# A change to a kernel

A Trainium2 kernel in raw Bass. Each change is traced through the code before it is run; then its result is given, and at the end why.

## The inputs

From the reference program:

~~~python
D_MODEL = 1024
BATCH = 1
SEQ = 512
DEPTH = 2
N_MIXERS = 2
MIX_WIDTH = D_MODEL
X_WIDTH = D_MODEL // 4
N_X_HEADS = 4
X_HEAD_DIM = X_WIDTH // N_X_HEADS
SEQ_MIX_WIDTH = MIX_WIDTH - X_WIDTH
LIN_HEAD_DIM = 128
N_LIN_HEADS = SEQ_MIX_WIDTH // LIN_HEAD_DIM
CONV_WIDTH = 4
CHUNK = 64
SB_HEAD_DIM = 64
N_SB_HEADS = SEQ_MIX_WIDTH // SB_HEAD_DIM
SB_BLOCK = 128
N_MEM = 256
D_FF = 4 * D_MODEL
EPS = 1e-6
N_A_LAYERS = (DEPTH + 1) // 2
N_B_LAYERS = DEPTH // 2
IN_A = 4 * SEQ_MIX_WIDTH + 2 * N_LIN_HEADS + X_WIDTH
IN_B = 3 * SEQ_MIX_WIDTH + X_WIDTH
DEPTH_2 = 1
MEM_LEN = 256
POOL_WIDTH = D_MODEL // 2
POOL_WINDOWS = (2, 4, 8, 16)
POOL_GROUPS = len(POOL_WINDOWS)
POOL_GROUP_WIDTH = POOL_WIDTH // POOL_GROUPS
DIFF_HEADS = 4
DIFF_HEAD_DIM = 64
DIFF_V_DIM = 2 * DIFF_HEAD_DIM
Q_WIDTH = DIFF_HEADS * 2 * DIFF_HEAD_DIM
ATTN_WIDTH = DIFF_HEADS * DIFF_V_DIM
MIX_WIDTH_2 = POOL_WIDTH + ATTN_WIDTH
Q_BLOCK = 128
ROPE_THETA = 10000.0
CROSS_HEADS = 4
NORM_EPS = 1e-6
def setup_inputs(seed=0):
    out = dict(first_inputs(seed))
    for name, value in second_inputs(seed + 1).items():
        if name != "x":
            out[name + "_2"] = value
    return out
def setup_inputs(seed=0):
    import zlib
    import numpy as np
    out = dict(_drawn_inputs(seed))
    spreads = {}
    factors = {'mem_norm': 3.485,
     'dt_bias_a': 8.0,
     'g_mix_2': 8.0,
     'pool_scale_2': 8.0,
     'lambda_q1_2': 8.0,
     'lambda_k1_2': 8.0,
     'lambda_q2_2': 4.113,
     'lambda_k2_2': 8.0,
     'g_subln_2': 34.511,
     'g_cross_2': 8.0,
     'g_mem_2': 8.0,
     'g_mlp_2': 16.411,
     'g_final_2': 8.03}
    for name, (base, spread) in spreads.items():
        noise = np.random.default_rng([zlib.crc32(name.encode()), seed]).standard_normal(out[name].shape)
        drawn = base * np.exp(spread * noise) if base else spread * noise
        out[name] = jnp.asarray(drawn.astype(out[name].dtype))
    for name, factor in factors.items():
        out[name] = (out[name] * factor).astype(out[name].dtype)
    return out
~~~

## The kernel

This version passes the check below. Parts that the changes do not touch are left out, as marked.

~~~python
import numpy as np
import concourse.bass as bass
from concourse import mybir
from contextlib import ExitStack
F32 = mybir.dt.float32
F32R = mybir.dt.float32r
ALU = mybir.AluOpType
ACT = mybir.ActivationFunctionType
AX = mybir.AxisListType
P = 128
S = 512
D = 1024
KD = D // P
NB = S // P
# ... lines 15 to 23 left out
PHASES = [
    ("A.mem", 2, "act"), ("B.mem", 2, "act"),
    ("A.qkv", 9, "dve"), ("A.memq", 1, "dve"), ("A.bg", 1, "dve"), ("A.gate", 3, "dve"),
# ... lines 27 to 44 left out
PARAMS = [("mem_norm", KD), ("pre_mix0", KD), ("pre_mix1", KD), ("post_mix0", KD), ("post_mix1", KD),
          ("pre_mlp0", KD), ("pre_mlp1", KD), ("post_mlp0", KD), ("post_mlp1", KD),
          ("g_mix", KD), ("g_cross", KD), ("g_mem", KD), ("g_mlp", KD), ("g_final", KD),
          ("conv", 18 * 4), ("a_log", 24), ("dt", 24), ("onorm", 1), ("pool_scale", 4), ("g_subln", 1),
# ... lines 49 to 54 left out
CONSTS = [("ident", P), ("tri_le", P), ("strict", P), ("cap", P), ("neg_tri", P), ("neg_ones", P), ("ones", P),
          ("level", 7 * P), ("causal_add", P), ("swap", P)]
# ... lines 57 to 60 left out
NCON = _at
SB_OFF = [0, 512, 1024, 896]
SB_WID = [512, 384, 256, 128]
SB_ALL = 1280
DF_OFF = [896, 1024, 512, 0]
# ... lines 66 to 72 stand in the diff
ma_pt ma_ri ma_s ma_tr mem2_in mem_in0 mem_in1 mem_in2 mem_in3 mixed o_mm ob_mm late_in ors ort osq oss out_dma
out_ready ow par_in gains_in pool_mm pool_s pool_z qd rcnt_in rk rope_cos rope_done rope_in
df_b rows_in rows_tr rq rs rsc rv sb_a sb_az sb_cap sb_e sb_l sb_m sb_o sb_rc sb_sp sb_half sb_t sb_u sb_z
# ... lines 76 to 80 left out
def program(nc, ws, xt_in, memt_in, memt2_in, par_in, con_in, rope_in, rcnt_in, out):
    ctx = ExitStack()
    with ctx:
        def sb(name, shape, dt=F32, scope=ctx, align=32):
            return scope.enter_context(nc.sbuf_tensor(name, shape, dt, align_bytes=align))
        sems = {}
# ... lines 87 to 125 left out
        PS = ctx.enter_context(nc.psum_tensor("PS", [P, 8, 512], F32))
        PSF = PS[:, :, :].rearrange("p b n -> p (b n)")
        def con(name, width=P):
            return CON[:, CCOL[name]:CCOL[name] + width]
# ... lines 130 to 177 left out
        with ExitStack() as sc:
            QC = sb("QC", [P, 4, S], scope=sc)
            KC = sb("KC", [P, 4, S], scope=sc)
# ... lines 181 to 183 left out
            COSIN = sb("COSIN", [P, 2, S], scope=sc)
            PA = sb("PA", [P, 2, 16 + S], scope=sc)
            LAM = sb("LAM", [P, 8], scope=sc)
# ... lines 187 to 192 stand in the diff
            CV = sb("CV", [P, MB, D], scope=sc)
        YF = Y[:, :, :].rearrange("p k n -> p (k n)")
        CONV_IN = [YF[:, 0:515], YF[:, 520:1035]]
# ... lines 196 to 238 left out
        def four(ap):
            return ap.unsqueeze(1).to_broadcast([P, NB, 64])
# ... lines 241 to 246 left out
        def bc_blocks(ap):
            return ap.unsqueeze(1).to_broadcast([P, NB, P])
        def per_block(ap):
            return ap.unsqueeze(2).to_broadcast([P, NB, P])
# ... lines 251 to 273 left out
        def score_at(c, b):
            return DF_OFF[b] + (0 if c == 0 else 256 if b == 1 else 1536)
# ... lines 276 to 308 left out
        def _(sp):
# ... lines 310 to 316 left out
            sp.dma_start(CON[:, :], con_in).then_inc(sems["const_in"], 16)
# ... lines 318 to 333 left out
        def _(pool):
            pool.memset(EPST[:, :], EPS).then_inc(sems["eps"], 1)
            pool.memset(ONE1[:, :], 1.0).then_inc(sems["eps"], 1)
            for e in range(2):
                pool.memset(CONV_IN[e][:, 0:3], 0.0).then_inc(sems["cb_zero"], 1)
            def sum_squares(name, n=S):
                base = SQ_BASE[name]
                a0 = ADD_BASE[SUMS.index(name)]
                for k in range(1, ADDS[SUMS.index(name)] + 1):
                    pool.wait_ge(sems["sq"], base + k + 1)
                    if k == 1:
                        if a0:
                            pool.wait_ge(sems["ss"], SUMS.index(name))
                        pool.tensor_tensor(SQA[:, 0:n], SQ[:, base % 4, 0:n], SQ[:, (base + 1) % 4, 0:n],
                                           ALU.add).then_inc(sems["sqa"], 1)
                    else:
                        pool.wait_ge(sems["sqa"], a0 + k - 1)
                        pool.tensor_tensor(SQA[:, 0:n], SQA[:, 0:n], SQ[:, (base + k) % 4, 0:n],
                                           ALU.add).then_inc(sems["sqa"], 1)
# ... lines 353 to 377 left out
            pool.wait_ge(sems["const_in"], 16)
            pool.wait_ge(sems["ss"], sums_done("A.in"))
            for o in (0, 64):
                lv = con("level", 7 * P)[o:o + 64].rearrange("p (l n) -> p l n", l=7)
                pool.tensor_copy(LEVELS[o:o + 64], lv[:, 0:6, o:o + 64]).then_inc(sems["eps"], 1)
                pool.tensor_copy(IDC[o:o + 64], con("ident")[o:o + 64, o:o + 64]).then_inc(sems["eps"], 1)
            pool.wait_ge(sems["eps"], 6)
            def level_masks(g):
                for lv in range(6):
                    for e in range(3):
# ... lines 388 to 393 left out
                        pool.tensor_tensor(chunks(BT[e][lv % 2]), chunks(LTC[e]), four(LEVELS[:, lv, :]), ALU.mult)\
                            .then_inc(sems["bt"], 1)
# ... lines 396 to 432 left out
            for r in range(KEY_UNITS):
                keys = CK[:, 2 * r:2 * r + 2, :]
                pool.tensor_tensor(keys, keys, RS2[:, :].unsqueeze(1).to_broadcast([P, 2, MEM]), ALU.mult).then_inc(sems["ck"], 1)
# ... lines 436 to 439 left out
        def _(pe):
            I_ = con("ident")
            def mm(o, l, r, start, stop, **kw):
                return pe.matmul(o, l, r, start=start, stop=stop, **kw)
            def sum_tokens(name, nt=NB):
# ... lines 445 to 453 left out
                for b in range(nt):
                    last = mm(PS[:, 4, b:b + 1], blk(SQA[:, :], b), con("ones")[:, 0:1], b == 0, alone,
                              skip_group_check=True)
                if not alone:
                    pe.wait_ge(sems["sq"], m + 1)
                    for b in range(nt):
                        last = mm(PS[:, 4, b:b + 1], blk(SQ[:, m % 4, :], b), con("ones")[:, 0:1], False, True,
                                  skip_group_check=True)
                last.then_inc(sems["ss"], 1)
            def spread_tokens(name, nt=NB):
# ... lines 464 to 466 left out
                last.then_inc(sems["bc"], 1)
# ... lines 468 to 613 left out
            def memory_beside(a, q, k, v, places, ready):
                sbank, tbank = MEM_BANKS[a]
                def scores(i):
                    h, half = i // 2, i % 2
                    if i:
                        pe.wait_ge(sems["ma_exp"], 2 * (8 * a + i))
                    else:
                        ready()
                    for b in range(2):
                        last = mm(PS[:, sbank, b * MEM:(b + 1) * MEM], blk(q(h), 2 * half + b), k(h), True, True)
                    last.then_inc(sems["ma_s"], 1)
# ... lines 625 to 649 left out
            def cross_attention(q, k, v):
                chunks = 2
                def scores(h):
                    e = h % 2
                    if h != 1:
                        pe.wait_ge(sems["emptied_dve"], emptied("dve", R0["C.cq"] + (2 if h == 0 else 3), 1))
                    if h >= 2:
                        pe.wait_ge(sems["ma_exp"], 4 * (8 + h - 1))
                    for b in range(NB):
                        for c in range(chunks):
                            last = mm(PSF[:, (4 * e) * 512 + b * MEM:(4 * e) * 512 + (b + 1) * MEM], blk(q(h, c), b), k(h, c),
                                      c == 0, c == chunks - 1)
                    last.then_inc(sems["ma_s"], 1)
# ... lines 663 to 743 left out
            def delta_net():
# ... lines 745 to 790 left out
                def invert(g, between):
                    for lv in range(6):
                        for e in range(3):
                            pe.wait_ge(sems["bt"], 18 * g + 3 * lv + e + 1)
# ... lines 795 to 800 left out
                        for e in range(3):
                            pe.wait_ge(sems["lv_yc"], 18 * g + 3 * lv + e - 2)
                            if lv == 1:
                                pe.wait_ge(sems["at"], 3 * g + e + 1)
# ... lines 805 to 909 left out
                pe.wait_ge(sems["late_in"], 2)
# ... lines 911 to 918 left out
            def norm_sums(g, bank):
                pe.wait_ge(sems["osq"], 3 * g + 6)
                for e in range(3):
                    for b in range(NB):
                        last = mm(PS[:, bank, NB * e + b:NB * e + b + 64], blk(KDC[e], b), con("ones")[:, 0:64], True, True)
                last.then_inc(sems["oss"], 1)
            def norm_rows(n, bank):
                pe.wait_ge(sems["ors"], n // 3 + 1)
                for b in range(NB):
                    c = NB * (n % 3) + b
                    last = mm(PS[:, bank, b * P:(b + 1) * P], NRM[:, 1, c:c + 1].to_broadcast([P, P]), I_, True, True)
# ... lines 930 to 937 left out
            def stick_block(n, h, i, count=1):
                o = SB_BASE[n % 2] + sb_at(h, i)
                return PSF[:, o:o + count * P]
            def stick_scores(n):
# ... lines 942 to 946 left out
                for x, h, i in ((0, 0, 4), (1, 1, 0), (2, 0, 0), (3, 1, 1), (4, 0, 1), (5, 1, 2), (6, 0, 2), (7, 1, 3),
# ... lines 948 to 952 left out
                    last = mm(stick_block(n, h, i), KB[hs, g, j * P:(j + 1) * P], QB[hs, g, t * P:(t + 1) * P], x < 3, False,
                              skip_group_check=True)
# ... lines 955 to 957 left out
            def stick_breaking():
                def tails(n):
                    e, c = n % 2, n % 2
                    pe.wait_ge(sems["sb_t"], n + 1)
                    for h in range(2):
                        if c == 0:
                            mm(stick_block(n, h, 0, 2), con("neg_ones"), TAIL[:, e, 256 * h:256 * h + 256], False, False,
                               skip_group_check=True)
                            mm(stick_block(n, h, 2), con("neg_ones"), SP[e][:, sb_at(h, 3):sb_at(h, 3) + P], False, False, skip_group_check=True)
                        else:
                            mm(stick_block(n, h, 0), con("neg_ones"), TAIL[:, e, 256 * h:256 * h + P], False, False,
                               skip_group_check=True)
                            mm(stick_block(n, h, 1, 2), con("neg_ones"), diagonals(SP[e])[:, h, :, :], False, False,
                               skip_group_check=True)
                    for o, w in ((0, 512), (512, 512), (1024, 256)):
                        last = mm(PSF[:, SB_BASE[e] + o:SB_BASE[e] + o + w], con("neg_tri"), SP[e][:, o:o + w], False, True,
                                  skip_group_check=True)
                    last.then_inc(sems["sb_rc"], 1)
                def apply(n):
# ... lines 977 to 980 left out
                    for i, (t, j) in enumerate(SB_BLOCKS[c]):
                        for h in range(2):
                            last = mm(PS[64 * h:64 * h + 64, SB_OUT[g % 2], t * P:(t + 1) * P], VB[:, g, j, 64 * h:64 * h + 64],
                                      AW[e][:, sb_at(h, i):sb_at(h, i) + P], i == 0 and c == 0, j == t, skip_group_check=True)
                    last.then_inc(sems["sb_o"], 1)
                stick_scores(1)
                for n in range(12):
                    tails(n)
                    if n:
                        apply(n - 1)
                    if n + 2 < 12:
# ... lines 992 to 1007 stand in the diff
                        pe.wait_ge(sems["mixed"], g - 1)
                    mm(PS[:, 6 + g % 2, :], par("w_pool", g * P, P), UT[:, g, 16:16 + S], True, True).then_inc(sems["pool_mm"], 1)
                def memory_part(r, t):
                    u = R0["C.mem"] + r
                    s, c = u % 2, slice(t * P, (t + 1) * P)
                    out = PS[:, 5, t * UC:(t + 1) * UC]
                    if t == 0:
                        pe.wait_ge(sems["lo"], u + 1)
                        if r:
                            pe.wait_ge(sems["emptied_act"], emptied("act", u - 1, 1))
                    for k in range(KD):
                        if r == t == 0:
                            pe.wait_ge(sems["hl"], split_done("mem2", k))
                        mm(out, MH2[:, k, c], WH[s][:, k, :], k == 0, False)
                        mm(out, ML2[:, k, c], WH[s][:, k, :], False, False)
                        last = mm(out, MH2[:, k, c], WL[s][:, k, :], False, k == KD - 1)
                    last.then_inc(sems["tile"], 1)
                def turn(h, r):
                    n = 3 * h + r
                    if n:
                        pe.wait_ge(sems["df_at"], n)
# ... lines 1029 to 1033 left out
                def apply(h, r):
                    pe.wait_ge(sems["df_at"], 3 * h + r + 1)
                    if h and r == 0:
                        pe.wait_ge(sems["df_sq"], h)
                    for j in ((0,), (1, 3), (2,))[r]:
                        last = mm(PS[:, 6, j * P:S], VC[:, h, j, :], DAT[:, SB_OFF[j]:SB_OFF[j] + SB_WID[j]], r == 0, r == 2,
                                  skip_group_check=True)
                    if r == 2:
                        last.then_inc(sems["df_o"], 1)
                pe.wait_ge(sems["rope_done"], 8)
# ... lines 1044 to 1070 stand in the diff
                    for j in range(2):
                        bank = PS[:, 2 * (u % 2) + j, :]
                        wh, wl = WH[u % 2][:, k, j * P:(j + 1) * P], WL[u % 2][:, k, j * P:(j + 1) * P]
                        mm(bank, wh, HH[:, k, :], k == 0, False)
# ... lines 1075 to 1078 left out
                def head_sums(h):
                    pe.wait_ge(sems["df_sq"], h + 1)
                    for b in range(NB):
                        last = mm(PS[:, 7, NB * h + b:NB * h + b + 64], blk(SQ[:, h, :], b), con("ones")[:, 0:64], True, True)
                    if h == 3:
                        last.then_inc(sems["df_ss"], 1)
                def head_factors(h):
                    for b in range(NB):
                        last = mm(PS[:, 4 + h, b * P:(b + 1) * P], COEF[:, NB * h + b:NB * h + b + 1].to_broadcast([P, P]),
                                  I_, True, True)
                    last.then_inc(sems["df_bc"], 1)
                pe.wait_ge(sems["emptied_act"], emptied("act", R0["C.mem"] + 3, 1))
                pe.wait_ge(sems["df_at"], 12)
# ... lines 1092 to 1119 left out
            pe.wait_ge(sems["const_in"], 16)
# ... lines 1121 to 1125 left out
            projection("A.bg")
            pe.wait_ge(sems["kv_t"], 2)
            def beside_gate(n):
                for t in (2 * n, 2 * n + 1):
# ... lines 1130 to 1132 left out
                    for b in range(NB):
                        c = NB * t + b if t < 6 else 256 + NB * (t - 6) + b
                        last = mm(PS[:, 6, c:c + 64], blk(SQ[:, t % 4, :], b), con("ones")[:, 0:64], True, True)
                    last.then_inc(sems["l2ss"], 1)
                if n == 0:
                    pe.wait_ge(sems["emptied_dve"], emptied("dve", R0["A.bg"], 1))
                    for b in range(NB):
                        last = pe.transpose(PS[:, 5, b * 12:(b + 1) * 12], blk(BGT[0:12, :], b), I_[0:12, 0:12])
                    last.then_inc(sems["bg_tr"], 1)
                if n == 3:
                    mm(PS[:, 5, 64:88], con("tri_le"), SC[:, :, 0, :], True, True)
                    mm(PS[:, 5, 96:120], con("ones"), SC[:, :, 0, :], True, True).then_inc(sems["gc_mm"], 1)
# ... lines 1145 to 1197 left out
        def _(act):
            def A(o, i, f, **kw):
                return act.activation(o, i, f, **kw)
            def split_hi(u, i=None, step=0):
# ... lines 1202 to 1205 left out
                A(WH[s][:, :, :], STG[s][:, :, :], ACT.Copy).then_inc(sems["hi"], 1)
            def split_hi_half(u, half):
# ... lines 1208 to 1212 left out
                A(WH[s][:, ks, :], STG[s][:, ks, :], ACT.Copy).then_inc(sems["hi" if half else "hi0"], 1)
# ... lines 1214 to 1220 left out
            def operand(q, sums, src, gain, ready, used=None, hh=HH, n=S, k0=0, k1=KD):
                if used is not None:
                    act.wait_ge(sems["tile"], 2 * used)
                for k in range(k0, k1):
                    ready(k)
                    A(hh[:, k, 0:n], src[:, k, 0:n], ACT.Copy, scale=par(gain, k)).then_inc(sems["hh"], 1)
# ... lines 1227 to 1230 left out
            def factor(name):
                act.wait_ge(sems["bc"], bcast_done(name))
                A(RS[:, :], PS[:, 4, :], ACT.Copy).then_inc(sems["rs"], 1)
            def units(name, norm=None, evac=None, behind=None, post=None):
                def fn(u, i, step):
                    first = u == R0[name] and i is None
                    if post and u == R0[name] + NU[name] - 1:
# ... lines 1238 to 1244 left out
                        A(Y[:, KD - 1, :], bank, ACT.Copy).then_inc(sems["emptied_act"], 1)
# ... lines 1246 to 1261 left out
            def memory_unit(u, dst, norm=None):
# ... lines 1263 to 1266 left out
                for t in range(MB):
                    act.wait_ge(sems["tile"], 2 * u + t + 1)
                    A(dst(t), PS[:, 2 * (u % 2) + t, 0:UC], ACT.Copy, scale=RSC[:, t:t + 1]).then_inc(sems["emptied_act"], 1)
# ... lines 1270 to 1314 left out
            def key_weights(r):
                act.wait_ge(sems["keys_in"], 16 * (r + 1))
                A(KEY_WH[:, :, :], KEY_STG[r % 2][:, :, :], ACT.Copy).then_inc(sems["key_hi"], 1)
            def key_operand(L):
                def fn(r):
                    if r == 1:
                        act.wait_ge(sems["keys_x"], 16 * (L + 1))
                        for k in range(KD):
                            A(KXH[:, k, :], KEY_X[:, k, :], ACT.Copy, scale=par("g_mem", k)).then_inc(sems["key_hi"], 1)
                        key_weights(2 * L)
                return fn
            def key_tiles(r):
                act.wait_ge(sems["key_mm"], r + 1)
                A(CK[:, KEY_AT[r]:KEY_AT[r] + 2, :].rearrange("p f n -> p (f n)"), PS[:, 7, :], ACT.Copy).then_inc(sems["ck"], 1)
            def out_tile(name, sums):
                def evac(u, i, step, j):
# ... lines 1331 to 1334 left out
                    A(Y[:, k, :], bank, ACT.Copy).then_inc(sems["emptied_act"], 1)
# ... lines 1336 to 1397 left out
            def delta_net():
# ... lines 1399 to 1403 left out
                            act.wait_ge(sems["at"], n - 2)
# ... lines 1405 to 1421 left out
                def last_level(g):
# ... lines 1423 to 1425 left out
                    for e in range(3):
                        n = 3 * g + e
                        act.wait_ge(sems["lv_p"], 18 * g + 15 + e + 1)
                        A(off_corner(QKV[:, 6 + n, :]), chunks(PS[0:64, e, 0:256]), ACT.Copy, scale=-1.0).then_inc(sems["xf"], 1)
                def solved(g):
                    for e in range(3):
                        n = 3 * g + e
                        act.wait_ge(sems["u_mm"], 2 * n + 1)
                        A(QKV[:, 12 + n, :], PS[:, e, :], ACT.Copy).then_inc(sems["u_sb"], 1)
                def outputs():
                    for e in range(3):
                        act.wait_ge(sems["o_mm"], e + 1)
                        A(QKV[:, e, :], PS[:, 5 + e, :], ACT.Copy).then_inc(sems["osq"], 1)
# ... lines 1439 to 1448 left out
                A(RQK[:, 6:12, :].rearrange("p t b -> p (t b)"), SMALL[:, 6, :], ACT.Sqrt).then_inc(sems["late_in"], 1)
# ... lines 1450 to 1484 left out
            def stick_size(n):
# ... lines 1486 to 1489 left out
                A(SP[e], PSF[:, SB_BASE[e]:SB_BASE[e] + SB_ALL], ACT.Abs).then_inc(sems["sb_az"], 1)
# ... lines 1491 to 1496 left out
            def stick_breaking():
# ... lines 1498 to 1500 left out
                for n in range(12):
# ... lines 1502 to 1505 left out
                    A(AW[e], PSF[:, SB_BASE[e]:SB_BASE[e] + SB_ALL], ACT.Exp).then_inc(sems["sb_a"], 1)
# ... lines 1507 to 1518 left out
            def pair_out(g):
                act.wait_ge(sems["sb_o"], 2 * g + 2)
                A(HH[:, g, :], PS[:, SB_OUT[g % 2], :], ACT.Copy).then_inc(sems["hh"], 1)
            def values(name, dst):
                def fn(r):
                    for j in range(2):
                        t = 2 * r + j
                        act.wait_ge(sems["vtr"], VIDX[name] + t + 1)
                        A(dst[:, t, :, :].rearrange("p b n -> p (b n)"), PS[:, 5 + t % 2, :], ACT.Copy).then_inc(sems["vrow"], 1)
# ... lines 1528 to 1541 left out
            for k in range(0, KD, 2):
                act.wait_ge(sems[f"first{k // 2}"], 16)
                A(WH[0][:, k:k + 2, :], STG[0][:, k:k + 2, :], ACT.Copy).then_inc(sems["hi"] if k == KD - 2 else sems["hi0"], 1)
                act.wait_ge(sems[f"mem_in{k // 2}"], 16)
                for kk in (k, k + 1):
                    A(MH[:, kk, :], MX[:, kk, :], ACT.Copy, scale=par("mem_norm", kk)).then_inc(sems["hh"], 1)
# ... lines 1548 to 1550 left out
            def stream_hi(k0, k1):
                act.wait_ge(sems[f"x_in{k0 // 4}"], 16)
                for k in range(k0, k1):
                    A(HH[:, k, :], XT[:, k, :], ACT.Copy, scale=par("pre_mix0", k)).then_inc(sems["hh"], 1)
# ... lines 1555 to 1573 left out
            A(KT_MEM[0][:, :, :].rearrange("p f n -> p (f n)"), PS[:, 5, :], ACT.Copy).then_inc(sems["kv_t"], 1)
# ... lines 1575 to 1579 left out
            A(KT_MEM[1][:, :, :].rearrange("p f n -> p (f n)"), PS[:, 6, :], ACT.Copy).then_inc(sems["kv_t"], 1)
            act.wait_ge(sems["par_in"], 16)
            def conv_tile(u, i, step, j):
# ... lines 1583 to 1587 left out
                A(CONV_ACC[j], CONV_IN[j][:, 0:S], ACT.Copy, scale=w).then_inc(sems["conv0"], 1)
                if j:
                    for jj in range(2):
                        tt = 2 * (u - R0["A.qkv"]) + jj
                        act.wait_ge(sems["conv"], lin(3 * (tt - jj) + 5 + jj, 6 * step, i))
# ... lines 1593 to 1604 left out
            def decays_1():
                act.wait_ge(sems["bg"], 1)
# ... lines 1607 to 1612 left out
            def decays_2():
# ... lines 1614 to 1617 left out
                A(SC[:, :, 4, :], gc.rearrange("p (h b) -> p h b", b=NB), ACT.Copy, scale=-1.0).then_inc(sems["sc_act"], 1)
                A(row_in(0), twice, ACT.Copy).then_inc(sems["rows_in"], 1)
# ... lines 1620 to 1627 left out
            def beside_memory(i):
# ... lines 1629 to 1644 left out
                elif i == 6:
                    act.wait_ge(sems["rows_tr"], 1)
                    A(ROWS_HI.bitcast(F32R), PS[0:64, 5, P:4 * P], ACT.Copy).then_inc(sems["sc_act"], 1)
# ... lines 1648 to 1657 left out
            A(LATE[:, :], con("causal_add"), ACT.Copy).then_inc(sems["late_in"], 1)
            A(IDENT4[:, :].rearrange("p (b n) -> p b n", b=NB), bc_blocks(con("ident")), ACT.Copy).then_inc(sems["late_in"], 1)
# ... lines 1660 to 1669 left out
            def value_tiles(r, j):
                u = R0["B.v"] + r
                act.wait_ge(sems["tile"], 2 * u + j + 1)
                for t in (2 * j, 2 * j + 1):
                    last = A(VB[:, 2 * r:2 * r + 2, t, :],
                             PS[:, value_bank(2 * r + j), (t % 2) * UC:(t % 2 + 1) * UC].rearrange("p (a n) -> p a n", a=2),
                             ACT.Copy, scale=RSC[:, t:t + 1])
# ... lines 1677 to 1701 left out
            units("B.out", evac=out_tile("B.out", "B.post"), post="B.post", behind=key_operand(1))
            operand("B.mlp", "B.mlp", XT, "pre_mlp1", lambda k: x_new("B.post", k), used=R0["B.mlp"])
            key_tiles(2)
# ... lines 1705 to 1710 stand in the diff
            def gate_sig(u, i, step, j):
                k = 2 * (u - R0["C.gate"]) + j
                act.wait_ge(sems["emptied_dve"], emptied("dve", u, j))
# ... lines 1714 to 1717 left out
            def memory_norm(r):
                if r == 1:
                    root("mem2", MB)
                elif r == 2:
                    act.wait_ge(sems["bc"], bcast_done("mem2"))
                    A(RS2[:, :], PS[:, 4, 0:MEM], ACT.Copy).then_inc(sems["rs"], 1)
            units("C.gate", evac=gate_sig, behind=memory_norm)
            act.wait_ge(sems["lam"], 2)
            A(LAM[:, 2:4], LAM[:, 0:2], ACT.Exp).then_inc(sems["lam_act"], 1)
            act.wait_ge(sems["tile"], 2 * R0["C.mem"])
# ... lines 1728 to 1740 stand in the diff
            def turned_weights(h, r):
                act.wait_ge(sems["df_tr"], 3 * h + r + 1)
                if h and r == 0:
                    act.wait_ge(sems["df_o"], h)
                n = SB_ALL - 1024 if r == 2 else 512
                A(DAT[:, 512 * r:512 * r + n], PS[:, 7, 0:n], ACT.Copy).then_inc(sems["df_at"], 1)
            def memory_values(r):
                act.wait_ge(sems["tile"], 2 * (R0["C.mem"] + r) + 2)
                act.wait_ge(sems["rsc"], sums_done("mem2"))
                for t in range(MB):
                    A(CV[:, t, UC * r:UC * (r + 1)], PS[:, 5, t * UC:(t + 1) * UC], ACT.Copy, scale=RSC[:, t:t + 1])\
# ... lines 1752 to 1769 stand in the diff
                A(SQ[:, h, :], PS[:, 6, :], ACT.Square).then_inc(sems["df_sq"], 1)
            split_hi(R0["C.out"] + 1)
            act.wait_ge(sems["df_w"], 2)
            A(RMSD, RMSD, ACT.Sqrt, scale=1.0 / P, bias=EPST[:, 0:1]).then_inc(sems["df_rt"], 1)
            for h in range(4):
                act.wait_ge(sems["df_g"], 2 * h + 2)
# ... lines 1776 to 1793 left out
        def _(dve):
            def stt(o, a, s_, b, op0, op1):
                return dve.scalar_tensor_tensor(out=o, in0=a, scalar=s_, in1=b, op0=op0, op1=op1)
            def tt(o, a, b, op):
                return dve.tensor_tensor(o, a, b, op)
# ... lines 1799 to 1836 left out
            def add_to(dst, name):
                def evac(u, i, step, j):
                    k = 2 * (u - R0[name]) + j
                    tt(dst[:, k, :], dst[:, k, :], PS[:, 2 * (u % 2) + j, :], ALU.add).then_inc(sems["emptied_dve"], 1)
                return evac
            def mlp(L):
# ... lines 1843 to 1856 left out
                def down(u, i, step, t, j):
                    dve.wait_ge(sems["tile"], lin(2 * u + j + 1, 2 * step, i))
                    tt(dst[:, t, :], dst[:, t, :], PS[:, 2 * (u % 2) + j, :], ALU.add).then_inc(sems["emptied_dve"], 1)
# ... lines 1860 to 1902 left out
            def post_and_operand(post, gain, q, gain_in):
                invert(post)
                dve.wait_ge(sems["bc"], bcast_done(post))
# ... lines 1906 to 1914 left out
                for k in range(KD):
                    dve.wait_ge(sems["y_scaled"], n + k + 1)
                    tt(XT[:, k, :], XT[:, k, :], PS[:, 5 + k % 2, :], ALU.add).then_inc(sems["x_new"], 1)
# ... lines 1918 to 1929 left out
            def half_normalise(a, i):
# ... lines 1931 to 1935 left out
                tt(p, p, MST[:, e, 3, 0:2].unsqueeze(2).to_broadcast([P, 2, MEM]), ALU.mult).then_inc(sems["ma_p"], 1)
# ... lines 1937 to 1940 left out
            def cross_attention(scale):
                def top(h):
# ... lines 1943 to 1945 left out
                    dve.tensor_reduce(MST[:, e, 0, :], PSF[:, 2048 * e:2048 * e + 1024].rearrange("p (b m) -> p b m", b=NB),
                                      AX.X, ALU.max).then_inc(sems["ma_max"], 1)
                    dve.wait_ge(sems["ma_max"], n + 1)
                    dve.tensor_scalar(MST[:, e, 1, :], MST[:, e, 0, :], -scale, None, ALU.mult).then_inc(sems["ma_nm"], 1)
                def normalise(h):
# ... lines 1951 to 1956 left out
                    tt(p, p, MST[:, e, 3, :].unsqueeze(2).to_broadcast([P, NB, MEM]), ALU.mult).then_inc(sems["ma_p"], 1)
# ... lines 1958 to 1969 left out
            def delta_net():
                def prepare(g):
# ... lines 1972 to 1983 left out
                    for e in range(3):
                        n = 3 * g + e
                        dve.wait_ge(sems["kq_mm"], 2 * n + 2)
                        tt(AT[e], PS[:, e, :], DT[e], ALU.mult).then_inc(sems["at"], 1)
# ... lines 1988 to 2014 left out
                def norm_sums(g, bank):
                    dve.wait_ge(sems["oss"], g + 1)
                    tt(NRM[:, 0, :].rearrange("p (h b) -> p h b", b=NB), PS[:, bank, 0:12].rearrange("p (h b) -> p h b", b=NB),
                       SC[:, 3 * g:3 * g + 3, 3, :], ALU.add).then_inc(sems["ow"], 1)
# ... lines 2019 to 2053 left out
                dve.wait_ge(sems["late_in"], 3)
# ... lines 2055 to 2096 left out
            def stick_breaking():
                def softplus(n):
                    e, c = n % 2, n % 2
                    dve.wait_ge(sems["sb_l"], n + 1)
                    stt(SP[e], PSF[:, SB_BASE[e]:SB_BASE[e] + SB_ALL], 0.0, SP[e], ALU.max, ALU.add).then_inc(sems["sb_sp"], 1)
# ... lines 2102 to 2107 left out
                    if c == 0:
                        tt(tail[:, :, 1, :], five[:, :, 2, :], d[:, :, 0, :], ALU.add).then_inc(sems["sb_u"], 1)
                        dve.wait_ge(sems["sb_u"], n // 2 + 1)
                        tt(tail[:, :, 0, :], five[:, :, 1, :], tail[:, :, 1, :], ALU.add).then_inc(sems["sb_t"], 1)
                    else:
                        tt(tail[:, :, 0, :], five[:, :, 1, :], d[:, :, 0, :], ALU.add).then_inc(sems["sb_t"], 1)
# ... lines 2114 to 2155 left out
            dve.wait_ge(sems["const_in"], 16)
            dve.wait_ge(sems["par_in"], 16)
            dve.wait_ge(sems["cb_zero"], 2)
            def conv_tile(u, i, step, j):
                r = u - R0["A.qkv"]
                if r:
                    dve.wait_ge(sems["conv"], lin(6 * r - 1 + j, 6 * step, i))
                tt(CONV_IN[j][:, 3:3 + S], PS[:, 2 * (u % 2) + j, :], RS[:, :], ALU.mult).then_inc(sems["emptied_dve"], 1)
                if j:
                    for tap in range(1, 4):
                        for jj in range(2):
                            tj = 2 * (u - R0["A.qkv"]) + jj
                            if tap == 1:
                                dve.wait_ge(sems["conv0"], lin(tj + 1, 2 * step, i))
                            else:
                                dve.wait_ge(sems["conv"], lin(6 * (tj // 2) + 2 * (tap - 2) + jj + 1, 6 * step, i))
                            c = PCOL["conv"] + 4 * tj + tap
                            w = PAR[:, c:c + 1] if i is None else PAR[:, bass.ds(i * (8 * step) + c, 1)]
                            stt(CONV_ACC[jj], CONV_IN[jj][:, tap:tap + S], w, CONV_ACC[jj], ALU.mult, ALU.add)\
                                .then_inc(sems["conv"], 1)
# ... lines 2176 to 2188 left out
            def decays_1():
                dve.wait_ge(sems["bg_tr"], 1)
                dve.tensor_copy(BG[:, :, :], PS[:, 5, 0:48].rearrange("p (b h) -> p h b", b=NB)).then_inc(sems["bg"], 1)
                dve.wait_ge(sems["bg"], 1)
# ... lines 2193 to 2199 left out
            def marks():
                one = con("ident")
# ... lines 2202 to 2206 left out
            def decays_2():
# ... lines 2208 to 2212 left out
                dve.tensor_copy(row, sm[2].unsqueeze(1).to_broadcast([P, 2, 24])).then_inc(sems["rows_in"], 1)
# ... lines 2214 to 2282 left out
            for n in range(2):
                dve.tensor_tensor_reduce(out=PA[:, n, 64:128], in0=par(("lq1", "lq2")[n], 0, 64), in1=par(("lk1", "lk2")[n], 0, 64),
                                         scale=1.0, scalar=0.0, op0=ALU.mult, op1=ALU.add, accum_out=LAM[:, n:n + 1])\
# ... lines 2286 to 2288 left out
            def pool_windows(g):
# ... lines 2290 to 2297 left out
                for lv in range(g + 1):
# ... lines 2299 to 2301 left out
                    tt(dst[:, 16:16 + S], src[:, 16:16 + S], src[:, 16 - sh:16 - sh + S], ALU.add).then_inc(sems["pool_s"], 1)
# ... lines 2303 to 2308 left out
            def rope(t):
                x = (QC if t < 4 else KC)[:, t % 4, :]
# ... lines 2311 to 2317 left out
                tt(x, x, r, ALU.add).then_inc(sems["rope_done"], 1)
            units("C.u", norm="C.in", evac=scaled_to(lambda t: UT[:, t, 16:16 + S], "C.u"))
            units("C.qk", evac=scaled_to(lambda t: QC[:, t, :] if t < 4 else KC[:, t - 4, :], "C.qk"), behind=pool_windows)
# ... lines 2321 to 2331 left out
            operand_lo("mem2", MX2, "g_mem", MH2, ML2, MEM)
            dve.wait_ge(sems["lam_act"], 1)
            tt(LAM[:, 4:5], LAM[:, 3:4], LAM[:, 2:3], ALU.subtract).then_inc(sems["lam"], 1)
# ... lines 2335 to 2351 stand in the diff
            def pooled(g):
                dve.wait_ge(sems["pool_mm"], g + 1)
                dve.wait_ge(sems["sig"], g + 1)
                stt(GC_[:, g, :], PS[:, 6 + g % 2, :], par("pool_scale", g), GC_[:, g, :], ALU.mult, ALU.mult)\
                    .then_inc(sems["mixed"], 1)
            def difference(h):
                hb4 = slice(NB * h, NB * h + NB)
                dve.wait_ge(sems["df_exp"], 8 * h + 8)
                dve.reciprocal(COEF[:, hb4], SUM1[:, hb4]).then_inc(sems["df_ri"], 1)
                dve.wait_ge(sems["df_ri"], 2 * h + 1)
                stt(COEF[:, hb4], COEF[:, hb4], LAM[:, 5:6], SUM0[:, hb4], ALU.mult, ALU.mult).then_inc(sems["df_ri"], 1)
                dve.wait_ge(sems["df_ri"], 2 * h + 2)
                for b in range(NB):
                    o = slice(DF_OFF[b], DF_OFF[b] + DF_WID[b])
                    stt(DP0[h % 2][:, o], DP1[:, o], COEF[:, NB * h + b:NB * h + b + 1], DP0[h % 2][:, o], ALU.mult, ALU.add)\
                        .then_inc(sems["df_a"], 1)
# ... lines 2368 to 2370 left out
            pooled(1)
            pooled(2)
            pooled(3)
# ... lines 2374 to 2385 stand in the diff
            dve.wait_ge(sems["df_ss"], 1)
            tt(RMSD, PS[:, 7, 0:4 * NB], RI0, ALU.mult).then_inc(sems["df_w"], 1)
            dve.wait_ge(sems["df_w"], 1)
# ... lines 2389 to 2393 left out
            for h in range(5):
                if h < 4:
                    dve.wait_ge(sems["df_bc"], h + 1)
                    stt(QC[:, h, :], QC[:, h, :], par("g_subln"), PS[:, 4 + h, :], ALU.mult, ALU.mult).then_inc(sems["df_g"], 1)
                    dve.wait_ge(sems["df_g"], 2 * h + 1)
                    stt(GC_[:, 4 + h, :], QC[:, h, :], 1.0 - LAM_INIT, GC_[:, 4 + h, :], ALU.mult, ALU.mult)\
                        .then_inc(sems["df_g"], 1)
# ... lines 2401 to 2425 left out
def kernel(**inputs):
# ... lines 2427 to 2433 left out
    def place(name, w, c0=0, r0=0, at=0, n=None):
        for r in range(NU[name] if n is None else n):
            ws[U0[name] + at + r] = unit(w, c0 + UC * r, r0)
    def place_mlp(name, up, down):
        for q in range(QUARTERS):
            place(name, up, c0=D * q, at=8 * q, n=4)
            place(name, down, r0=D * q, at=8 * q + 4, n=4)
# ... lines 2441 to 2445 left out
    ws[U0["A.bg"]].reshape(P, KD, UC)[:, :, 0:12] = wa[:, 4 * W:4 * W + 12].reshape(KD, P, 12).transpose(1, 0, 2)
# ... lines 2447 to 2484 left out
    con = np.zeros((P, NCON), f)
    r, c = np.arange(P)[:, None], np.arange(P)[None, :]
    def const(name, v, at=0):
# ... lines 2488 to 2516 left out
~~~

## The check

Each version is built for the chip and then run in the instruction-level simulator with its race detector on. The run must end, and the outputs must be finite and agree with the reference within bounds. A version can fail by a data race, a semaphore race, a deadlock, NaN or inf, wrong values, a read of memory that it has not written, or a refusal by the build. The simulator fills memory that was never written with NaN and refuses most reads of bytes that still belong to an earlier tile. The race detector takes semaphore waits and drains, with what follows from them, as order. Queue order serves between TensorE's matmuls and transposes, except in the row-tile case below; on another engine it does not order a compute instruction's write after an earlier compute instruction's read, whatever the distance. It also counts as data races, when nothing orders them, two engines on one PSUM bank and 32-partition quadrant, reads included; two matmuls from different row tiles of one tiling mode into one bank and quadrant; and two Pool instructions in which different Q7 cores both read or both write the same 16 partitions, the cores being counted from each operand's start partition. A wait on an engine's compute instruction covers its earlier compute instructions. Most reads of SBUF or PSUM bytes last written under another tensor's name are refused, padding included.

## Change 1, to the kernel above

~~~diff
--- before.py
+++ after.py
@@ -66,7 +66,7 @@
 DF_WID = [128, 256, 384, 512]
 LAM_INIT = 0.8 - 0.6
 SEMAPHORES = """
-at bc bg bg_tr bt cb_zero const_in conv conv0 df_a df_at df_bc df_exp df_g df_mask df_max
+at bc bg bg_tr bt cb_zero const_in conv conv0 df_a df_at df_bc df_exp df_g df_max df_s1
 df_nm df_o df_r0 df_ri df_rs df_rt df_s df_sq df_ss df_tr df_w d_exp
 emptied_act emptied_dve eps first0 first1 first2 first3 gate_silu gated gc_mm hh hi hi0 hl kb kq_mm kr_mm kv_t kv_tr l2sq
 l2ss lam lam_act lo load0 load1 lo0 lt lv_p lv_x lv_y lv_yc ma_exp ma_max ma_nm ma_o ma_out ma_p
@@ -187,6 +187,7 @@
             DST = sb("DST", [P, 5, 4 * NB], scope=sc)
             DMX = sb("DMX", [P, 2, 2, NB], scope=sc)
             RS2 = sb("RS2", [P, MEM], scope=sc)
+            MASK = sb("MASK", [P, 2, P], F32R, scope=sc)
         with ExitStack() as sc:
             CQ_GAP = sb("CQ_GAP", [P, 8256], scope=sc)
             CQ = sb("CQ", [P, KD, S], scope=sc)
@@ -992,16 +993,35 @@
                         stick_scores(n + 2)
                 apply(11)
             def layer_c_mixer():
-                def scores(h):
+                def score(h, c, b):
+                    return mm(PSF[:, score_at(c, b):score_at(c, b) + DF_WID[b]], QC[64 * c:64 * c + 64, h, b * P:(b + 1) * P],
+                              KC[64 * c:64 * c + 64, h, 0:DF_WID[b]], (c, b) in ((0, 1), (0, 2), (0, 3), (1, 2), (1, 3)), False,
+                              skip_group_check=True)
+                def mask(c, b):
+                    o = score_at(c, b) + b * P
+                    return mm(PSF[:, o:o + P], MASK[:, 0, :], MASK[:, 1, :], False, True, skip_group_check=True)
+                def first_scores(h):
+                    if h:
+                        pe.wait_ge(sems["df_exp"], 8 * h - 4)
+                    for b in (3, 2, 0):
+                        score(h, 0, b)
+                    if h:
+                        pe.wait_ge(sems["df_exp"], 8 * h - 3)
+                    score(h, 0, 1).then_inc(sems["df_b"], 1)
+                    for b in (3, 2, 0):
+                        mask(0, b)
+                    pe.wait_ge(sems["df_b"], h + 1)
+                    score(h, 1, 1)
+                    mask(0, 1)
+                    mask(1, 1).then_inc(sems["df_s"], 1)
+                def second_scores(h):
                     if h:
                         pe.wait_ge(sems["df_exp"], 8 * h)
-                    for c, b in ((0, 1), (1, 3), (0, 3), (1, 2), (0, 2), (1, 0), (0, 0), (1, 1)):
-                        if b == 1 and c:
-                            pe.wait_ge(sems["df_b"], h + 1)
-                        last = mm(PSF[:, score_at(c, b):score_at(c, b) + DF_WID[b]], QC[64 * c:64 * c + 64, h, b * P:(b + 1) * P],
-                                  KC[64 * c:64 * c + 64, h, 0:DF_WID[b]], True, True)
-                        if b == 1:
-                            last.then_inc(sems["df_s" if c else "df_b"], 1)
+                    for b in (3, 2, 0):
+                        score(h, 1, b)
+                    for b in (3, 2, 0):
+                        last = mask(1, b)
+                    last.then_inc(sems["df_s1"], 1)
                 def pooled(g):
                     pe.wait_ge(sems["pool_z"], g + 1)
                     if g >= 2:
@@ -1044,27 +1064,33 @@
                 pe.wait_ge(sems["emptied_dve"], emptied("dve", R0["C.gate"] + 3, 1))
                 pe.wait_ge(sems["vrow"], 4)
                 pe.wait_ge(sems["rs"], copies_done("mem2"))
-                scores(0)
+                pe.wait_ge(sems["late_in"], 5)
+                first_scores(0)
+                second_scores(0)
                 pooled(0)
                 pooled(1)
                 memory_part(0, 0)
+                memory_part(0, 1)
                 pooled(2)
                 pooled(3)
                 for h in range(4):
                     if h < 3:
-                        scores(h + 1)
+                        first_scores(h + 1)
                     pe.wait_ge(sems["df_a"], 4 * h + 4)
                     if h == 0:
                         pe.wait_ge(sems["mixed"], 4)
                     turn(h, 0)
-                    memory_part(h, 1)
+                    if h < 3:
+                        second_scores(h + 1)
                     turn(h, 1)
                     apply(h, 0)
+                    if h < 3:
+                        memory_part(h + 1, 0)
                     turn(h, 2)
                     apply(h, 1)
+                    if h < 3:
+                        memory_part(h + 1, 1)
                     apply(h, 2)
-                    if h < 3:
-                        memory_part(h + 1, 0)
             def out_between_heads(u):
                 def tile_k(k):
                     pe.wait_ge(sems["hl"], split_done("C.mix", k))
@@ -1705,6 +1731,8 @@
             mlp(1)
             operand("C.in", "C.in", XT, "g_mix", lambda k: x_new("B.post2", k), used=R0["C.u"])
             key_tiles(3)
+            A(MASK[:, 0, :], con("ident"), ACT.Copy).then_inc(sems["late_in"], 1)
+            A(MASK[:, 1, :], con("causal_add"), ACT.Copy).then_inc(sems["late_in"], 1)
             units("C.u", norm="C.in")
             units("C.qk")
             value_units("C.v", VC)
@@ -1728,13 +1756,13 @@
             for k in range(KD):
                 A(MH2[:, k, :], MX2[:, k, :], ACT.Copy, scale=par("g_mem", k)).then_inc(sems["hh"], 1)
             def exponentials(h, c):
-                act.wait_ge(sems["df_nm"], 2 * h + 2)
+                act.wait_ge(sems["df_nm"], 2 * h + c + 1)
                 if c:
                     if h:
                         act.wait_ge(sems["df_a"], 4 * h)
                 elif h >= 2:
                     act.wait_ge(sems["df_tr"], 3 * h - 3)
-                for b in range(NB):
+                for b in (1, 0, 2, 3):
                     o, n = DF_OFF[b], DF_WID[b]
                     A((DP1 if c else DP0[h % 2])[:, o:o + n], PSF[:, score_at(c, b):score_at(c, b) + n], ACT.Exp, scale=64 ** -0.5,
                       bias=DMX[:, c, 1, b:b + 1], accum_out=DST[:, c, NB * h + b:NB * h + b + 1]).then_inc(sems["df_exp"], 1)
@@ -1752,18 +1780,19 @@
                         .then_inc(sems["emptied_act"], 1)
             exponentials(0, 0)
             exponentials(0, 1)
+            memory_values(0)
             for g in range(4):
                 act.wait_ge(sems["mixed"], g + 1)
                 mix_hi("C.mix", g, GC_[:, g, :])
             for h in range(4):
+                if h < 3:
+                    exponentials(h + 1, 0)
                 turned_weights(h, 0)
                 turned_weights(h, 1)
-                if h < 3:
-                    exponentials(h + 1, 0)
-                memory_values(h)
                 turned_weights(h, 2)
                 if h < 3:
                     exponentials(h + 1, 1)
+                    memory_values(h + 1)
                     split_hi(R0["C.mem"] + h + 2)
                 act.wait_ge(sems["df_o"], h + 1)
                 A(QC[:, h, :], PS[:, 6, :], ACT.Copy)
@@ -2335,17 +2364,9 @@
             dve.wait_ge(sems["lam"], 3)
             dve.tensor_scalar(LAM[:, 5:6], LAM[:, 4:5], -LAM_INIT, None, ALU.add).then_inc(sems["lam"], 1)
             def top(h, c):
-                dve.wait_ge(sems["df_s"], h + 1)
-                if c:
-                    three = PSF[:, 1408:2944].rearrange("p (a n) -> p a n", n=512)[:, :, 0:P]
-                else:
-                    three = PSF[:, 384:1536].rearrange("p (a n) -> p a n", n=384)[:, :, 0:P]
-                one = PSF[:, 2304:2432] if c else PSF[:, 896:1024]
-                tt(three, three, con("causal_add").unsqueeze(1).to_broadcast([P, 3, P]), ALU.add).then_inc(sems["df_mask"], 1)
-                tt(one, one, con("causal_add"), ALU.add).then_inc(sems["df_mask"], 1)
-                dve.wait_ge(sems["df_mask"], 4 * h + 2 * c + 2)
-                for b in range(NB):
-                    last = dve.tensor_reduce(DMX[:, c, 0, b:b + 1], PSF[:, score_at(c, b):score_at(c, b) + DF_WID[b]], AX.X, ALU.max)
+                dve.wait_ge(sems["df_s1" if c else "df_s"], h + 1)
+                for b, cc in ((0, 1), (2, 1), (3, 1)) if c else ((1, 1), (0, 0), (1, 0), (2, 0), (3, 0)):
+                    last = dve.tensor_reduce(DMX[:, cc, 0, b:b + 1], PSF[:, score_at(cc, b):score_at(cc, b) + DF_WID[b]], AX.X, ALU.max)
                 last.then_inc(sems["df_max"], 1)
                 dve.wait_ge(sems["df_max"], 2 * h + c + 1)
                 dve.tensor_scalar(DMX[:, c, 1, :], DMX[:, c, 0, :], -(64 ** -0.5), None, ALU.mult).then_inc(sems["df_nm"], 1)
@@ -2374,12 +2395,12 @@
             for g in range(4):
                 mix_lo("C.mix", g, GC_[:, g, :])
             dve.wait_ge(sems["lam"], 4)
-            difference(0)
             for h in range(4):
                 if h < 3:
                     top(h + 1, 0)
+                difference(h)
+                if h < 3:
                     top(h + 1, 1)
-                    difference(h + 1)
                 split_lo(R0["C.mem"] + h + 2)
             dve.reciprocal(RI0, SUM0).then_inc(sems["df_r0"], 1)
             dve.wait_ge(sems["df_r0"], 1)
~~~

### Trace

1. The hunks, in order.
 - Semaphores: `df_mask` goes and `df_s1` comes.
 - Buffers: `MASK` [P,2,P] F32R, 1 KiB per partition, ends the layer C scope.
 - PE: `scores` splits into `first_scores` and `second_scores`, with mask matmuls into PSUM banks 0 to 4. The schedule of turns, memory parts and applies is rearranged.
 - ACT: two copies into `MASK` raise `late_in`; the exponentials wait `2*h+c+1` and go in block order 1,0,2,3; `memory_values` moves earlier.
 - DVE: `top` loses the mask adds and reads (1,1) in its first half; `difference(h)` moves between the two tops.

2. Layout. `DF_OFF = [896, 1024, 512, 0]`, widths 128, 256, 384, 512.
 - c=0: b3 at 0..512 (bank 0), b2 at 512..896 and b0 at 896..1024 (bank 1), b1 at 1024..1280 (bank 2).
 - c=1: b1 at 1280..1536 (bank 2), b3 at 1536..2048 (bank 3), b2 at 2048..2432 and b0 at 2432..2560 (bank 4).
 - `mask` uses `score_at(c, b) + b * P`, the last 128 columns of each block, which is the diagonal. For b=2, c=1 that is 2304..2432, as in the removed code.

3. Do the start flags clear a neighbour's partial sum? Starts are (0,1),(0,2),(0,3),(1,2),(1,3). Bank 1 gets (0,2) with start, then (0,0) without; bank 2 gets (0,1) then (1,1); bank 4 gets (1,2) then (1,0). The Trainium skill's PSUM page says a start clears the bits of the whole bank and a later matmul overwrites where they are clear. Every non-start score therefore overwrites, and each mask then adds onto set bits. `skip_group_check=True` covers the interleaved groups. Off-diagonal columns never receive a stop, but stop has no effect by the same page, and the existing `apply` also leaves columns 0..255 of bank 6 without one.

4. Row tiles. Scores take rows 0..63 for c=0 and 64..127 for c=1. Only bank 2 receives both. `score(h, 0, 1).then_inc(sems["df_b"], 1)` and `pe.wait_ge(sems["df_b"], h + 1)` stand between them. Does the mask after a score race? A mask has K=128, another tiling mode, and the check's rule names different row tiles of one mode; queue order serves here.

5. Mask values and legality. Identity transposed times `causal_add` gives `causal_add[m, n]`, the orientation the DVE add used. Both operands are F32R and are written as F32R by ACT, as `ROWS_HI.bitcast(F32R)` is. The constant's magnitude is in left-out lines; a finite one well below the float32 maximum survives rounding as a mask.

6. Is `MASK` written before its read? Printed ACT increments of `late_in` are the `RQK` square root, `LATE` and `IDENT4`, matching DVE's wait for 3. The two new ones make 5, and PE waits 5 before `first_scores(0)`. Both halves of `MASK` are filled completely. Earlier tenants of its bytes are in left-out allocations; the copies follow `operand("C.in", ...)`, behind B.post2, and `key_tiles(3)`, behind the last key matmul. The later overlay holds `CQ_GAP` 8256, `CQ` 4096 and `CV` 2048 floats. Whether it reaches `MASK` rests on lines 181 to 183; the new tensor comes after `RS2`, which has to outlive `CV`'s neighbours less strictly. Taking the unseen three as `VC` 2048, `UT` 2112 and `GC_` 4096, the gap ends exactly where `GC_` begins, and `CV` covers `COSIN` and most of `PA`, stopping before `LAM`. That reading is an inference.

7. `memory_values(0)` is earlier now: does it overwrite something live? Under that reading, `COSIN` is done by `rope_done` 8. `PA` is worked by DVE in `pool_windows`, before `top(0, ...)`; ACT has passed `df_nm` 2, which covers earlier DVE instructions. No printed DVE line after top reads `PA`.

8. Score overwrites. For h=1, banks 0 and 1 are written after `df_exp` 4, all of exponentials(0,0). Bank 2 needs (0,1,b=1) too: the order `(1, 0, 2, 3)` makes it the fifth increment, and the wait is 8*1-3 = 5. For h=3 the waits are 20 and 21, likewise. `second_scores(h)` waits 8h, so banks 3 and 4 are read out. DVE reads precede through `df_nm`, which ACT awaited.

9. Can two engines meet in a bank? While PE fills banks 0 and 1, ACT reads, of the score banks 0 to 4, at most 3, 4 and, until increment 8h-3, bank 2. `top(h,0)` reads banks 0 to 2 only after `df_s`, raised by `mask(1, 1)`; PE goes on in 3 and 4. ACT's exponentials(h,0) read 0 to 2 after `df_nm` 2h+1, when DVE has left them; `top(h,1)` reads 3 and 4 only. No overlap.

10. `DMX` write after read on DVE. `top(h,0)` now writes `DMX[:, 1, 0, 1]`, last read by the `tensor_scalar` of `top(h-1,1)`. Queue order does not serve. The chain is `df_nm` 2h from that read, ACT's exponential b=1, `df_exp` 8h-3, PE, `df_s` h+1, DVE's wait: closed. Columns `[:, c, 1, :]` follow ACT's last bias read through 8h-4 for c=0 and through 8h with `df_s1` for c=1. In `top(h,1)` the column 1 value came before `df_max` 2h+1, which DVE itself awaited.

11. Deadlock, start. PE issues all of head 0's scores with no later dependency, then pooled(0), pooled(1), memory parts (0,0) and (0,1). ACT finishes eight exponentials and `memory_values(0)`, which needs those memory parts, then `mix_hi`. PE's pooled(2) waits `mixed` 1 from DVE, which needs no ACT step behind `memory_values(0)`.

12. Loop h=0. PE first_scores(1) raises `df_s` 2; DVE top(1,0), then difference(0) with `df_exp` 8, gives `df_a` 4; PE turn(0,0), second_scores(1). ACT exponentials(1,0) need `df_nm` 3, already available, then turned weights give `df_at` 1, 2, 3 for PE's turns and applies. exponentials(1,1) need `df_nm` 4 from top(1,1), whose scores PE issued after turn(0,0). `memory_values(1)` needs memory parts (1,0),(1,1): these need the lo of C.mem+1, which the loop's splits, starting at C.mem+2, leave to earlier lines, and `emptied_act` from `memory_values(0)`. `split_hi(C.mem+2)` then feeds DVE's `split_lo`.

13. Loop h=1: memory_part(2,0) needs C.mem+2's lo, from DVE iteration 0; its top(1,1) and ACT's split are both reachable without PE iteration 1. h=2: part (3,0) needs C.mem+3, from iteration 1. h=3: no scores; difference(3) needs `df_exp` 32 from ACT iteration 2. No cycle appears.

14. Data reuse. `DP1` waits `df_a` 4h, now difference(h-1) before top(h,1): issued in time. `DP0[h % 2]` for h=2 waits `df_tr` 3, turn(0,2). Bank 5: part (r,0) waits the previous `memory_values`, and ACT waits both tiles. `QC[:, h, :]` is rewritten after `df_o` h+1, past both score halves of head h.

15. Removed waits: `df_mask` served only the removed adds among printed lines. The rest is neutral.

16. Forecast: a pass. The riskiest new access is PE's early start into bank 2 while exponentials of c=1 run, closed by `df_exp` 8h-3 with the order 1,0,2,3. What remains uncertain is `MASK`'s place among unseen allocations, a read or race fault if it overlaps, and after that the mask's constant in F32R.

Verdict before the run: it passes the check (chance of passing: 80 in 100).

### Result

The version passed the check. It also gave the right result on a Trainium2 chip.

## Why change 1 passed

A near version failed with a data race:

~~~text
PsumBankConflict: PSUM bank conflict (core 0): Activation READ(PS) and the earlier DVE READ(PS) both use PSUM bank 2, partitions 0-31, and nothing orders them: the earlier instruction is DVE instruction #1046 and engine Activation is only synchronized with DVE instructions through #1044.
Prior Instruction I-13375 : DVE TensorReduce out=[dt.float32@DMX_set+9:[[16, 128], [1, 1]]] in=[dt.float32@PS_set+1280:[[4096, 128], [1, 256]]] op=AluOpType.max axis=AxisListType.X 
[cut]
~~~

From that version to this one:

~~~diff
--- before.py
+++ after.py
@@ -996,5 +996,6 @@
                 def score(h, c, b):
                     return mm(PSF[:, score_at(c, b):score_at(c, b) + DF_WID[b]], QC[64 * c:64 * c + 64, h, b * P:(b + 1) * P],
-                              KC[64 * c:64 * c + 64, h, 0:DF_WID[b]], True, False, skip_group_check=True)
+                              KC[64 * c:64 * c + 64, h, 0:DF_WID[b]], (c, b) in ((0, 1), (0, 2), (0, 3), (1, 2), (1, 3)), False,
+                              skip_group_check=True)
                 def mask(c, b):
                     o = score_at(c, b) + b * P
@@ -2365,6 +2366,6 @@
             def top(h, c):
                 dve.wait_ge(sems["df_s1" if c else "df_s"], h + 1)
-                for b in range(NB):
-                    last = dve.tensor_reduce(DMX[:, c, 0, b:b + 1], PSF[:, score_at(c, b):score_at(c, b) + DF_WID[b]], AX.X, ALU.max)
+                for b, cc in ((0, 1), (2, 1), (3, 1)) if c else ((1, 1), (0, 0), (1, 0), (2, 0), (3, 0)):
+                    last = dve.tensor_reduce(DMX[:, cc, 0, b:b + 1], PSF[:, score_at(cc, b):score_at(cc, b) + DF_WID[b]], AX.X, ALU.max)
                 last.then_inc(sems["df_max"], 1)
                 dve.wait_ge(sems["df_max"], 2 * h + c + 1)
~~~

The weak place is bank 2, shared by (0,1) at 1024..1280 and (1,1) at 1280..1536. Both maxima are now taken in the first half of `top`, by `((1, 1), (0, 0), (1, 0), (2, 0), (3, 0))`. `df_nm` 2h+1 comes after them, and `exponentials(h, 0)` waits `2 * h + c + 1`. The second half reads only banks 3 and 4.

The near version looped `for b in range(NB)` in both halves. Its message shows DVE reading `PS_set+1280`, width 256, into `DMX_set+9`: that is (1,1), read in the second half. The opposing ACT instruction is cut; likely it is the exponential of (0,1), already released by the first half's `df_nm`. The deciding rule is the check's and the message's: two engines reading one PSUM bank and quadrant need an order. The Trainium skill's PSUM page says two reads collide too.

The near version also started every score with `True`. By that page, (0,0) would clear (0,2)'s bits in bank 1, and (1,1) would clear (0,1)'s in bank 2, so later masks would replace diagonal scores instead of adding. The printed message does not show this; it reports only the race. The tuple of starts prevents it here.

The trace in hindsight. The forecast was right. Step 9 decided it: "`top(h,1)` reads 3 and 4 only", with the first top held to `df_s` and ACT to `df_nm` 2h+1. Step 3 closed the start flags bank by bank. Step 16 ranked PE's early entry into bank 2 as riskiest; the near run shows the DVE read of (1,1) broke first, a risk step 9 had already closed. Steps 6 and 7 rest on inferred allocations from left-out lines, and step 5 on an unprinted constant; the pass settles those doubts for the simulator, and the right chip result agrees for the values.

To carry over. When a wait is split so that an engine starts on half of a set of PSUM blocks, list every bank holding blocks of both halves, and check that the other engine's reads and writes there finish before the early signal, or that the starting engine waits for them before it enters that bank. Where matmuls then add to blocks sharing a bank, check which start flags clear it.
